# Step-major token order for the normalised activations in the S5 input projection (Norm with `steps`, and the product slices that read it)

A Trainium2 kernel in raw Bass, reviewed for correctness before it was run.

## The reference

~~~python
import math
import jax
import jax.numpy as jnp
from jax import lax
import numpy as np
D_MODEL = 1024
BATCH = 1
SEQ = 1024
DEPTH = 2
DEC_BATCH = 8
DEC_SEQ = 4
PAST_LEN = 4096
PAGE_SIZE = 128
N_MIXERS = 2
N_ATTN_LAYERS = (DEPTH + 1) // 2
N_SSM_LAYERS = DEPTH // 2
N_HEADS = 8
Q_LORA = 384
KV_LORA = 256
QK_NOPE = 64
QK_ROPE = 32
QK_HEAD = QK_NOPE + QK_ROPE
V_HEAD = 64
ROPE_THETA = 10000.0
Q_BLOCK = 128
D_SSM = D_MODEL
SSM_GROUP = 16
N_GROUPS = D_SSM // SSM_GROUP
SSM_STATE = 64
DT_MIN = 0.001
DT_MAX = 0.1
D_FF = 2816
CONV_W = 3
NORM_EPS = 1e-6
kernel_name = 'mla_s5_convffn_hybrid_step'
def rmsnorm(x, g):
    xf = x.astype(jnp.float32)
    y = xf * lax.rsqrt(jnp.mean(xf * xf, axis=-1, keepdims=True) + NORM_EPS)
    return (y * g.astype(jnp.float32)).astype(x.dtype)
def rope_tables(pos):
    inv = ROPE_THETA ** (-jnp.arange(QK_ROPE // 2, dtype=jnp.float32) * (2.0 / QK_ROPE))
    ang = pos.astype(jnp.float32)[:, None] * inv[None, :]
    return jnp.cos(ang), jnp.sin(ang)
def apply_rope(x, cos, sin):
    half = x.shape[-1] // 2
    xf = x.astype(jnp.float32)
    x1, x2 = xf[..., :half], xf[..., half:]
    return jnp.concatenate([x1 * cos - x2 * sin, x2 * cos + x1 * sin], axis=-1).astype(x.dtype)
def mla_queries_latents(h, pos, w_in, g_qlat, w_q_up, g_kvlat, g_qn):
    proj = h @ w_in
    cq = proj[..., :Q_LORA]
    ckv = proj[..., Q_LORA:Q_LORA + KV_LORA]
    kpe = proj[..., Q_LORA + KV_LORA:]
    q = (rmsnorm(cq, g_qlat) @ w_q_up).reshape(h.shape[:-1] + (N_HEADS, QK_HEAD))
    cos, sin = rope_tables(pos)
    q = jnp.concatenate([q[..., :QK_NOPE],
                         apply_rope(q[..., QK_NOPE:], cos[:, None, :], sin[:, None, :])], axis=-1)
    q = rmsnorm(q, g_qn)
    return q, rmsnorm(ckv, g_kvlat), apply_rope(kpe, cos, sin)
def mla_keys_values(ckv, kpe, w_kv_up, g_kn):
    kv = (ckv @ w_kv_up).reshape(ckv.shape[:-1] + (N_HEADS, QK_NOPE + V_HEAD))
    k_nope, v = kv[..., :QK_NOPE], kv[..., QK_NOPE:]
    k_pe = jnp.broadcast_to(kpe[..., None, :].astype(k_nope.dtype), k_nope.shape[:-1] + (QK_ROPE,))
    k = rmsnorm(jnp.concatenate([k_nope, k_pe], axis=-1), g_kn)
    return k, v
def causal_attend(q, k, v, q_pos, k_pos):
    s = jnp.einsum('...qhd,...khd->...hqk', q, k).astype(jnp.float32) * (QK_HEAD ** -0.5)
    mask = k_pos[None, :] <= q_pos[:, None]
    s = jnp.where(mask, s, jnp.finfo(jnp.float32).min)
    p = jax.nn.softmax(s, axis=-1).astype(v.dtype)
    return jnp.einsum('...hqk,...khd->...qhd', p, v)
def mla_prompt(h, proj_w, kv_w, w_out):
    b, s, _ = h.shape
    pos = jnp.arange(s)
    q, ckv, kpe = mla_queries_latents(h, pos, *proj_w)
    k, v = mla_keys_values(ckv, kpe, *kv_w)
    nb = s // Q_BLOCK
    qb = jnp.moveaxis(q.reshape(b, nb, Q_BLOCK, N_HEADS, QK_HEAD), 1, 0)
    pb = pos.reshape(nb, Q_BLOCK)
    ob = lax.map(lambda a: causal_attend(a[0], k, v, a[1], pos), (qb, pb))
    o = jnp.moveaxis(ob, 0, 1).reshape(b, s, N_HEADS * V_HEAD)
    return o @ w_out, ckv, kpe
def mla_sample(h, ckv_pool, kpe_pool, page_table, proj_w, kv_w, w_out):
    b, t, _ = h.shape
    past = page_table.shape[1] * PAGE_SIZE
    q_pos = past + jnp.arange(t)
    k_pos = jnp.arange(past + t)
    q, ckv, kpe = mla_queries_latents(h, q_pos, *proj_w)
    def one_sequence(a):
        pt, q1, c1, r1 = a
        c_all = jnp.concatenate([ckv_pool[pt].reshape(past, KV_LORA).astype(c1.dtype), c1], axis=0)
        r_all = jnp.concatenate([kpe_pool[pt].reshape(past, QK_ROPE).astype(r1.dtype), r1], axis=0)
        k, v = mla_keys_values(c_all, r_all, *kv_w)
        return causal_attend(q1, k, v, q_pos, k_pos)
    o = lax.map(one_sequence, (page_table, q, ckv, kpe)).reshape(b, t, N_HEADS * V_HEAD)
    return o @ w_out, ckv, kpe
def s5_mixer(h, s0_re, s0_im, w_in, log_dt, a_re, a_im, b_re, b_im, c_re, c_im, d_skip, w_out):
    f32 = jnp.float32
    bsz, t, _ = h.shape
    u = (h @ w_in).astype(f32).reshape(bsz, t, N_GROUPS, SSM_GROUP)
    dt = jnp.exp(log_dt.astype(f32))
    ar = a_re.astype(f32)
    ai = a_im.astype(f32)
    mag = jnp.exp(ar * dt)
    lr = mag * jnp.cos(ai * dt)
    li = mag * jnp.sin(ai * dt)
    den = ar * ar + ai * ai
    cr = ((lr - 1.0) * ar + li * ai) / den
    ci = (li * ar - (lr - 1.0) * ai) / den
    br = b_re.astype(f32)
    bi = b_im.astype(f32)
    bbr = cr[..., None] * br - ci[..., None] * bi
    bbi = cr[..., None] * bi + ci[..., None] * br
    xr = jnp.einsum('btgc,gpc->btgp', u, bbr)
    xi = jnp.einsum('btgc,gpc->btgp', u, bbi)
    s0r = s0_re.astype(f32)
    s0i = s0_im.astype(f32)
    xr = xr.at[:, 0].add(lr * s0r - li * s0i)
    xi = xi.at[:, 0].add(lr * s0i + li * s0r)
    a_r = jnp.broadcast_to(lr, xr.shape)
    a_i = jnp.broadcast_to(li, xi.shape)
    def combine(e1, e2):
        a1r, a1i, b1r, b1i = e1
        a2r, a2i, b2r, b2i = e2
        return (a1r * a2r - a1i * a2i, a1r * a2i + a1i * a2r,
                a2r * b1r - a2i * b1i + b2r, a2r * b1i + a2i * b1r + b2i)
    _, _, sr, si = lax.associative_scan(combine, (a_r, a_i, xr, xi), axis=1)
    y = (jnp.einsum('gcp,btgp->btgc', c_re.astype(f32), sr)
         - jnp.einsum('gcp,btgp->btgc', c_im.astype(f32), si)
         + d_skip.astype(f32).reshape(N_GROUPS, SSM_GROUP) * u)
    y = jax.nn.gelu(y.reshape(bsz, t, D_SSM)).astype(h.dtype)
    g = y @ w_out
    out = g[..., :D_MODEL] * jax.nn.sigmoid(g[..., D_MODEL:])
    return out, sr[:, -1].astype(s0_re.dtype), si[:, -1].astype(s0_im.dtype)
def conv_ffn(h, prev, w_up, conv_w, conv_b, w_down):
    u = h @ w_up
    t = u.shape[1]
    xp = jnp.concatenate([prev.astype(u.dtype), u], axis=1)
    c = conv_b
    for j in range(CONV_W):
        c = c + conv_w[j] * xp[:, j:j + t]
    val, gate = c[..., :D_FF], c[..., D_FF:]
    return (jax.nn.silu(gate) * val) @ w_down, xp[:, t:]
def setup_inputs(seed: int = 0) -> dict:
    key = jax.random.key(seed)
    ks = iter(jax.random.split(key, 48))
    f32 = jnp.float32
    def nrm(shape, scale):
        return scale * jax.random.normal(next(ks), shape, f32)
    def gain(shape):
        return 1.0 + 0.05 * jax.random.normal(next(ks), shape, f32)
    n_pages = PAST_LEN // PAGE_SIZE
    n_used = DEC_BATCH * n_pages
    n_pool = n_used + max(1, n_used // 4)
    na, ns = N_ATTN_LAYERS, N_SSM_LAYERS
    x_prompt = nrm((BATCH, SEQ, D_MODEL), 1.0)
    x_sample = nrm((DEC_BATCH, DEC_SEQ, D_MODEL), 1.0)
    cache_ckv = nrm((na, n_pool, PAGE_SIZE, KV_LORA), 1.0)
    cache_kpe = nrm((na, n_pool, PAGE_SIZE, QK_ROPE), 1.0)
    state_ssm_re = nrm((ns, DEC_BATCH, N_GROUPS, SSM_STATE), 0.5)
    state_ssm_im = nrm((ns, DEC_BATCH, N_GROUPS, SSM_STATE), 0.5)
    state_conv = nrm((DEPTH, DEC_BATCH, CONV_W - 1, 2 * D_FF), 1.0)
    page_table = jax.random.permutation(next(ks), n_pool)[:n_used].reshape(DEC_BATCH, n_pages).astype(jnp.int32)
    attn_norm = gain((na, D_MODEL))
    attn_w_in = nrm((na, D_MODEL, Q_LORA + KV_LORA + QK_ROPE), D_MODEL ** -0.5)
    attn_q_lat_norm = gain((na, Q_LORA))
    attn_w_q_up = nrm((na, Q_LORA, N_HEADS * QK_HEAD), Q_LORA ** -0.5)
    attn_kv_lat_norm = gain((na, KV_LORA))
    attn_w_kv_up = nrm((na, KV_LORA, N_HEADS * (QK_NOPE + V_HEAD)), KV_LORA ** -0.5)
    attn_q_norm = gain((na, QK_HEAD))
    attn_k_norm = gain((na, QK_HEAD))
    attn_w_out = nrm((na, N_HEADS * V_HEAD, D_MODEL), (N_HEADS * V_HEAD) ** -0.5)
    ssm_norm = gain((ns, D_MODEL))
    ssm_w_in = nrm((ns, D_MODEL, D_SSM), D_MODEL ** -0.5)
    ssm_log_dt = jax.random.uniform(next(ks), (ns, N_GROUPS, SSM_STATE), f32,
                                    minval=math.log(DT_MIN), maxval=math.log(DT_MAX))
    ssm_a_re = -0.5 + nrm((ns, N_GROUPS, SSM_STATE), 0.01)
    ssm_a_im = math.pi * jnp.arange(SSM_STATE, dtype=f32) + nrm((ns, N_GROUPS, SSM_STATE), 0.01)
    ssm_b_re = nrm((ns, N_GROUPS, SSM_STATE, SSM_GROUP), (2 * SSM_GROUP) ** -0.5)
    ssm_b_im = nrm((ns, N_GROUPS, SSM_STATE, SSM_GROUP), (2 * SSM_GROUP) ** -0.5)
    ssm_c_re = nrm((ns, N_GROUPS, SSM_GROUP, SSM_STATE), SSM_STATE ** -0.5)
    ssm_c_im = nrm((ns, N_GROUPS, SSM_GROUP, SSM_STATE), SSM_STATE ** -0.5)
    ssm_d = nrm((ns, D_SSM), 1.0)
    ssm_w_out = nrm((ns, D_SSM, 2 * D_MODEL), D_SSM ** -0.5)
    ffn_norm = gain((DEPTH, D_MODEL))
    ffn_w_up = nrm((DEPTH, D_MODEL, 2 * D_FF), D_MODEL ** -0.5)
    ffn_conv_w = nrm((DEPTH, CONV_W, 2 * D_FF), CONV_W ** -0.5)
    ffn_conv_b = nrm((DEPTH, 2 * D_FF), 0.01)
    ffn_w_down = nrm((DEPTH, D_FF, D_MODEL), D_FF ** -0.5)
    return {
        'x_prompt': x_prompt, 'x_sample': x_sample,
        'cache_ckv': cache_ckv, 'cache_kpe': cache_kpe,
        'state_ssm_re': state_ssm_re, 'state_ssm_im': state_ssm_im,
        'state_conv': state_conv, 'page_table': page_table,
        'attn_norm': attn_norm, 'attn_w_in': attn_w_in, 'attn_q_lat_norm': attn_q_lat_norm,
        'attn_w_q_up': attn_w_q_up, 'attn_kv_lat_norm': attn_kv_lat_norm, 'attn_w_kv_up': attn_w_kv_up,
        'attn_q_norm': attn_q_norm, 'attn_k_norm': attn_k_norm, 'attn_w_out': attn_w_out,
        'ssm_norm': ssm_norm, 'ssm_w_in': ssm_w_in, 'ssm_log_dt': ssm_log_dt,
        'ssm_a_re': ssm_a_re, 'ssm_a_im': ssm_a_im, 'ssm_b_re': ssm_b_re, 'ssm_b_im': ssm_b_im,
        'ssm_c_re': ssm_c_re, 'ssm_c_im': ssm_c_im, 'ssm_d': ssm_d, 'ssm_w_out': ssm_w_out,
        'ffn_norm': ffn_norm, 'ffn_w_up': ffn_w_up, 'ffn_conv_w': ffn_conv_w,
        'ffn_conv_b': ffn_conv_b, 'ffn_w_down': ffn_w_down,
    }
def reference(x_prompt, x_sample, cache_ckv, cache_kpe, state_ssm_re, state_ssm_im, state_conv, page_table,
              attn_norm, attn_w_in, attn_q_lat_norm, attn_w_q_up, attn_kv_lat_norm, attn_w_kv_up,
              attn_q_norm, attn_k_norm, attn_w_out,
              ssm_norm, ssm_w_in, ssm_log_dt, ssm_a_re, ssm_a_im, ssm_b_re, ssm_b_im,
              ssm_c_re, ssm_c_im, ssm_d, ssm_w_out,
              ffn_norm, ffn_w_up, ffn_conv_w, ffn_conv_b, ffn_w_down):
    xp, xs = x_prompt, x_sample
    bp = xp.shape[0]
    conv_zero = jnp.zeros((bp, CONV_W - 1, 2 * D_FF), xp.dtype)
    ssm_zero = jnp.zeros((bp, N_GROUPS, SSM_STATE), jnp.float32)
    ckv_p, kpe_p, ckv_s, kpe_s = [], [], [], []
    sre_p, sim_p, sre_s, sim_s = [], [], [], []
    conv_p, conv_s = [], []
    for i in range(DEPTH):
        j = i // N_MIXERS
        if i % N_MIXERS == 0:
            proj_w = (attn_w_in[j], attn_q_lat_norm[j], attn_w_q_up[j], attn_kv_lat_norm[j], attn_q_norm[j])
            kv_w = (attn_w_kv_up[j], attn_k_norm[j])
            mp, c_p, r_p = mla_prompt(rmsnorm(xp, attn_norm[j]), proj_w, kv_w, attn_w_out[j])
            ms, c_s, r_s = mla_sample(rmsnorm(xs, attn_norm[j]), cache_ckv[j], cache_kpe[j], page_table,
                                      proj_w, kv_w, attn_w_out[j])
            ckv_p.append(c_p)
            kpe_p.append(r_p)
            ckv_s.append(c_s)
            kpe_s.append(r_s)
        else:
            ssm_w = (ssm_w_in[j], ssm_log_dt[j], ssm_a_re[j], ssm_a_im[j], ssm_b_re[j], ssm_b_im[j],
                     ssm_c_re[j], ssm_c_im[j], ssm_d[j], ssm_w_out[j])
            mp, r_p, i_p = s5_mixer(rmsnorm(xp, ssm_norm[j]), ssm_zero, ssm_zero, *ssm_w)
            ms, r_s, i_s = s5_mixer(rmsnorm(xs, ssm_norm[j]), state_ssm_re[j], state_ssm_im[j], *ssm_w)
            sre_p.append(r_p)
            sim_p.append(i_p)
            sre_s.append(r_s)
            sim_s.append(i_s)
        xp = xp + mp
        xs = xs + ms
        ffn_w = (ffn_w_up[i], ffn_conv_w[i], ffn_conv_b[i], ffn_w_down[i])
        fp, cv_p = conv_ffn(rmsnorm(xp, ffn_norm[i]), conv_zero, *ffn_w)
        fs, cv_s = conv_ffn(rmsnorm(xs, ffn_norm[i]), state_conv[i], *ffn_w)
        conv_p.append(cv_p)
        conv_s.append(cv_s)
        xp = xp + fp
        xs = xs + fs
    return (xp, xs,
            jnp.stack(ckv_p), jnp.stack(kpe_p), jnp.stack(sre_p), jnp.stack(sim_p), jnp.stack(conv_p),
            jnp.stack(ckv_s), jnp.stack(kpe_s), jnp.stack(sre_s), jnp.stack(sim_s), jnp.stack(conv_s))
_drawn_inputs = setup_inputs
def setup_inputs(seed=0):
    import zlib
    import numpy as np
    out = dict(_drawn_inputs(seed))
    spreads = {}
    factors = {'cache_kpe': 3.773,
     'attn_q_lat_norm': 7.87,
     'attn_q_norm': 7.988,
     'attn_k_norm': 8.0,
     'ssm_a_re': 4.056,
     'ffn_conv_b': 5.606}
    for name, (base, spread) in spreads.items():
        noise = np.random.default_rng([zlib.crc32(name.encode()), seed]).standard_normal(out[name].shape)
        drawn = base * np.exp(spread * noise) if base else spread * noise
        out[name] = jnp.asarray(drawn.astype(out[name].dtype))
    for name, factor in factors.items():
        out[name] = (out[name] * factor).astype(out[name].dtype)
    return out
~~~

## The kernel before

This version passed the check below.

Parts that the change does not touch are left out, as marked.

~~~python
from contextlib import ExitStack
import numpy as np
import concourse.bass as bass
from concourse import mybir
F32 = mybir.dt.float32
F32R = mybir.dt.float32r
I32 = mybir.dt.int32
ACT = mybir.ActivationFunctionType
ALU = mybir.AluOpType
AXX = mybir.AxisListType.X
P = 128
DM, KT = 1024, 8
TP, NSEQ, NDEC = 1024, 8, 4
TS = NSEQ * NDEC
T = TP + TS
CH = 352
NCH = T // CH
EPS = 1e-6
H, QL, KVL, NOPE, ROPE, VH = 8, 384, 256, 64, 32, 64
QKH = NOPE + ROPE
PROJ = QL + KVL + ROPE
SCALE = float(QKH) ** -0.5
PAST, PAGE = 4096, 128
NPAGE = PAST // PAGE
NEG = -1.0e30
NB = TP // P + 1
# ... lines 27 to 40 left out
def project(nc, io, resid, consts, keep):
    ident = consts["ident"]
    qT, kT, v_all, qT_s, kT_s, c_new = (keep[n] for n in ("qT", "kT", "v_all", "qT_s", "kT_s", "c_new"))
    with ExitStack() as ctx:
        def sb(name, shape, dt=F32):
            return ctx.enter_context(nc.sbuf_tensor("pj_" + name, shape, dt))
        def ps(name, shape):
            return ctx.enter_context(nc.psum_tensor("pj_" + name, shape, F32))
        def sem(name):
            return ctx.enter_context(nc.semaphore("pj_" + name))
# ... lines 51 to 149 left out
        def _(pool):
            pool.wait_ge(wts_in, 16 * 6)
            pool.wait_ge(wq_in, 16)
            for k in range(QL // P):
                nc.gpsimd.tensor_scalar(w_q[:, k, :], w_q[:, k, :], g_q[:, k:k + 1], None, ALU.mult).then_inc(wq_scaled, 1)
            nc.gpsimd.tensor_tensor(g_qk[:, 2:3], g_qk[:, 0:1], g_qk[:, 1:2], ALU.mult).then_inc(wq_scaled, 1)
            def step(b):
                n = rows_of(b)
                pool.wait_ge(x_kept, b + 1)
                nc.gpsimd.tensor_copy(resid[:, :, cols(b)], xT[:, :, 0:n]).then_inc(x_stored, 1)
            staged(pool, step, 0, NB - 1, NB)
        @block.tensor
        def _(pe):
# ... lines 163 to 201 left out
            def keys_values(b):
# ... lines 203 to 210 left out
                mm.then_inc(kv_done, 1)
            def turn_heads(b, first, done):
                n = rows_of(b)
                for h in range(H):
                    mm = nc.tensor.transpose(turn[0:QKH, h, 0:n], qk[0:n, first + h, :], ident[0:n, 0:n])
                mm.then_inc(done, 1)
            def step(i):
# ... lines 218 to 221 left out
                if in_range(i, 2, NB):
                    pe.wait_ge(h_done, i - 1)
                    wait_at_least(pe, k_kept, i - 2)
                    pe.wait_ge(l_kept, i if in_range(i, 1, NB) else i - 1)
                    turn_heads(i - 2, 0, q_turned)
                if in_range(i, 1, NB):
# ... lines 228 to 325 left out
        def _(dve):
            dve.wait_ge(wts_in, 16 * 6)
            def scale_rows():
                for k in range(KT):
                    if k % (KT // 2) == 0:
                        dve.wait_ge(w_in_in[k // (KT // 2)], 16)
                    nc.vector.tensor_scalar(w_in[:, k, :], w_in[:, k, :], g_x[:, k:k + 1], None, ALU.mult).then_inc(w_scaled, 1)
            def block_scale(b):
                n = rows_of(b)
                dve.wait_ge(x_sq, b + 1)
                wait_at_least(dve, x_sd, b)
                nc.vector.tensor_scalar(stat[0:n, 1:2], stat[0:n, 0:1], 1.0 / DM, EPS, ALU.mult, ALU.add).then_inc(x_ms, 1)
            def block_inverse(b):
                n = rows_of(b)
                dve.wait_ge(x_sd, b + 1)
                wait_at_least(dve, pj_kept, b)
                nc.vector.reciprocal(stat[0:n, 3:4], stat[0:n, 2:3]).then_inc(x_rs, 1)
            def norm_latents(b):
                n = rows_of(b)
                dve.wait_ge(l_sq, b + 1)
                nc.vector.tensor_scalar(stat[0:n, 6:8], stat[0:n, 4:6], EPS, None, ALU.add).then_inc(l_ms, 1)
                dve.wait_ge(l_sd, b + 1)
                nc.vector.reciprocal(stat[0:n, 10:12], stat[0:n, 8:10])
# ... lines 349 to 370 left out
            def norm_heads(b):
# ... lines 372 to 390 left out
                dve.drain()
                nc.vector.tensor_scalar(stat_qk[0:n, 0, :], stat_qk[0:n, 2, :], EPS, None, ALU.add).then_inc(h_ms, 1)
            def scale_heads(b):
                n = rows_of(b)
# ... lines 395 to 397 left out
                nc.vector.tensor_tensor(qk[0:n, :, :], qk[0:n, :, :],
                                        stat_qk[0:n, 2, :].unsqueeze(2).to_broadcast([n, 2 * H, QKH]), ALU.mult).then_inc(h_done, 1)
            def step(i):
                if in_range(i, 1, NB):
# ... lines 402 to 420 left out
def make_constants(nc, ctx):
    ident = ctx.enter_context(nc.sbuf_tensor("ident", [P, P], F32))
    ones = ctx.enter_context(nc.sbuf_tensor("ones", [P, P], F32))
    cleared = ctx.enter_context(nc.semaphore("consts_cleared"))
# ... lines 425 to 433 left out
def attend_prompt(nc, consts, keep, o_all):
    ident, qT, kT, v_all = consts["ident"], keep["qT"], keep["kT"], keep["v_all"]
    NQ = TP // P
    with ExitStack() as ctx:
        def sb(name, shape, dt=F32):
            return ctx.enter_context(nc.sbuf_tensor("pa_" + name, shape, dt))
        def sem(name):
            return ctx.enter_context(nc.semaphore("pa_" + name))
# ... lines 442 to 448 left out
        scores = ctx.enter_context(nc.psum_tensor("pa_scores", [P, 2, TP], F32))
        turn = ctx.enter_context(nc.psum_tensor("pa_turn", [P, 2, 4, P], F32))
        out = ctx.enter_context(nc.psum_tensor("pa_out", [P, 2, 512], F32))
# ... lines 452 to 464 left out
        GT = sum(len(g) for g in groups)
# ... lines 466 to 481 left out
        def _(pe):
# ... lines 483 to 504 left out
            def values(h, i):
# ... lines 506 to 514 left out
                mm.then_inc(o_done, 1)
            def head(h, half, first):
                for i in range(NQ):
                    score(h, half, i)
# ... lines 519 to 531 left out
        def _(dve):
            dve.wait_ge(mask_made, 1)
            def row_top(h, i):
# ... lines 535 to 540 left out
                dve.drain()
                nc.vector.tensor_scalar(top[:, i % 2:i % 2 + 1], top[:, 2 + i % 2:3 + i % 2], -SCALE, None, ALU.mult).then_inc(top_done, 1)
            def keep_probsT(h, i):
                n = h * NQ + i
# ... lines 545 to 552 left out
            def keep_out(h, i):
                n = h * NQ + i
                dve.wait_ge(p_done, n + 1)
                nc.vector.reciprocal(inv[:, i % 4:i % 4 + 1], mass[:, i % 4:i % 4 + 1]).then_inc(mass_done, 1)
                dve.drain()
                dve.wait_ge(o_done, n + 1)
                nc.vector.tensor_scalar(o_all[:, i, bass.ds(h * VH, VH)], out[:, i % 2, 0:VH],
                                        inv[:, i % 4:i % 4 + 1], None, ALU.mult).then_inc(o_kept, 1)
            def head(h, first):
                for i in range(NQ):
                    row_top(h, i)
# ... lines 564 to 581 left out
        def _(act):
# ... lines 583 to 592 left out
            def keep_probsT(h, i):
                n = h * NQ + i
                for x, (j, m) in enumerate(groups[i]):
                    if (before[i] + x) % 2 == 1:
# ... lines 597 to 600 left out
                        nc.scalar.activation(probsT[:, i % 2, j:j + m, :], turn[:, 1, 0:m, :], ACT.Copy).then_inc(pt_kept, 1)
            def head(h, first):
                for i in range(NQ):
                    exponentials(h, i)
# ... lines 605 to 614 left out
def attend_cache(nc, io, consts, keep, o_new):
    ident, ones = consts["ident"], consts["ones"]
    qT_s, kT_s, c_new = keep["qT_s"], keep["kT_s"], keep["c_new"]
    QC = H * NDEC
    KK = KVL // P
    GP = 4
    NG = NPAGE // GP
    RG = 4
    HALF = H * NOPE // 2
    with ExitStack() as ctx:
        def sb(name, shape, dt=F32):
            return ctx.enter_context(nc.sbuf_tensor("ca_" + name, shape, dt))
        def ps(name, shape):
            return ctx.enter_context(nc.psum_tensor("ca_" + name, shape, F32))
        def sem(name):
            return ctx.enter_context(nc.semaphore("ca_" + name))
# ... lines 631 to 721 left out
        def stream(b, page, at):
            for p in range(NPAGE):
                if not isinstance(b, int) or b < NSEQ:
                    page(b, p)
                if p in at:
                    at[p](b)
        def behind(work, b, p):
            if p >= 2:
                work(b, p - 2)
# ... lines 731 to 758 left out
        def _(pool):
# ... lines 760 to 770 left out
            def page(b, p):
                if p % GP == 0:
# ... lines 773 to 775 left out
                    if not isinstance(g, int) or g >= RG:
                        pool.wait_ge(kpe_ss, g - RG + 1)
                    nc.gpsimd.tensor_tensor(kpe_sq[:, at, :, :], kpe[:, at, :, :], kpe[:, at, :, :], ALU.mult).then_inc(kpe_sqd, 1)
                if p == 0 and (not isinstance(b, int) or b >= 2):
                    pool.wait_ge(pv_done, b - 1)
# ... lines 781 to 950 left out
        def _(dve):
# ... lines 952 to 1006 left out
            def mean_square(b):
                if in_range(b, 1, NSEQ):
# ... lines 1009 to 1013 left out
                    dve.drain()
                    nc.vector.tensor_scalar(rms[:, 0, :, :], ssum[:, s, :, :], 1.0 / QKH, EPS, ALU.mult, ALU.add).then_inc(ms_done, 1)
            def scale_scores(b):
                if in_range(b, 1, NSEQ):
# ... lines 1018 to 1027 left out
            def row_top(b):
                if in_range(b, 1, NSEQ):
                    dve.wait_ge(top_turned, b)
                    nc.vector.tensor_reduce(top_row[:, :], misc[0:QC, 0:P], AXX, ALU.max)
                    dve.drain()
                    nc.vector.tensor_scalar(top_diag[:, :], ident[0:QC, 0:QC], top_row[:, 0:1], None, ALU.mult).then_inc(diag_done, 1)
            def shift(b):
                if in_range(b, 1, NSEQ):
# ... lines 1036 to 1038 left out
            def mean(b):
                if in_range(b, 2, NSEQ):
                    dve.wait_ge(pv_done, b - 1)
                    nc.vector.reciprocal(inv_mass[:, :], misc[0:QC, KVL:KVL + 1])
                    dve.drain()
                    nc.vector.tensor_scalar(mean_c[:, :], misc[0:QC, 0:KVL], inv_mass[:, 0:1], None, ALU.mult).then_inc(mean_done, 1)
            def step(b):
                if isinstance(b, int) and b == NSEQ:
# ... lines 1047 to 1051 left out
            nc.vector.tensor_copy(o_new[:, :], kn[0:TS, 0, 0, :]).then_inc(o_kept, 1)
def three_pass(nc, out, w_hi, w_lo, x_hi, x_lo, first, last):
    passes = ((w_hi, x_hi), (w_hi, x_lo), (w_lo, x_hi))
    for n, (w, x) in enumerate(passes):
        for c in range(NCH):
            mm = nc.tensor.matmul(out(c), w, x(c), start=(first and n == 0), stop=(last and n == 2))
    return mm
def chunk(c):
    return slice(c * CH, (c + 1) * CH)
def add_attention(nc, io, consts, resid, o_all, o_new):
    ident = consts["ident"]
    KO = H * VH // P
    with ExitStack() as ctx:
        def sb(name, shape, dt=F32):
            return ctx.enter_context(nc.sbuf_tensor("ao_" + name, shape, dt))
        def sem(name):
            return ctx.enter_context(nc.semaphore("ao_" + name))
# ... lines 1069 to 1073 left out
        turn = ctx.enter_context(nc.psum_tensor("ao_turn", [P, 2, KO, P], F32))
        acc = ctx.enter_context(nc.psum_tensor("ao_acc", [P, 2, NCH, 512], F32))
# ... lines 1076 to 1109 left out
                mm.then_inc(done, 1)
        @block.scalar
        def _(act):
            for b in range(NB):
                n = rows(b)
                act.wait_ge(turned, b + 1)
                nc.scalar.activation(oT_hi[:, :, b * P:b * P + n], turn[:, b % 2, :, 0:n], ACT.Copy).then_inc(hi_done, 1)
            act.wait_ge(w_in, 16)
            for k in range(KO):
                nc.scalar.activation(w_hi[:, k, :], w[:, k, :], ACT.Copy).then_inc(w_split, 1)
        @block.vector
        def _(dve):
            for b in range(NB):
                n = rows(b)
                dve.wait_ge(hi_done, b + 1)
                nc.vector.tensor_tensor(oT_lo[:, :, b * P:b * P + n], turn[:, b % 2, :, 0:n], oT_hi[:, :, b * P:b * P + n], ALU.subtract).then_inc(lo_done, 1)
            for k in range(KO):
                dve.wait_ge(w_split, k + 1)
                nc.vector.tensor_tensor(w_lo[:, k, :], w[:, k, :], w_hi[:, k, :], ALU.subtract).then_inc(w_low, 1)
            for m in range(KT):
                dve.wait_ge(done, m + 1)
                cur = resid[:, m, :].rearrange("p (c n) -> p c n", c=NCH)
                nc.vector.tensor_tensor(cur, cur, acc[:, m % 2, :, 0:CH], ALU.add).then_inc(added, 1)
class Norm:
    def __init__(self, nc, sem, consts, resid, gain, work, total, inv, spread, h_hi, h_lo):
        self.nc, self.consts, self.resid, self.gain, self.h_hi, self.h_lo = nc, consts, resid, gain, h_hi, h_lo
        self.work, self.total, self.inv, self.spread = work, total, inv, spread
        self.slots = work.shape[1]
        self.squared = sem("n_squared")
        self.summed = sem("n_summed")
        self.spread_done = sem("n_spread")
        self.ms_done = sem("n_ms")
        self.sd_done = sem("n_sd")
        self.scaled = sem("n_scaled")
        self.hi_done = sem("n_hi")
        self.lo_done = sem("n_lo")
    def on_tensor(self, pe):
        pe.wait_ge(self.summed, KT - 1)
        for c in range(NCH):
            self.nc.tensor.matmul(self.spread[:, c, 0:CH], self.consts["ones"][:, :], self.total[:, chunk(c)],
                                  start=True, stop=True).then_inc(self.spread_done, 1)
    def on_scalar(self, act, meanwhile=lambda: None):
        nc = self.nc
        for k in range(KT):
            if k >= self.slots:
                act.wait_ge(self.summed, max(1, k - self.slots))
            nc.scalar.activation(self.work[:, k % self.slots, 0:T], self.resid[:, k, :], ACT.Square).then_inc(self.squared, 1)
        meanwhile()
        for c in range(NCH):
            act.wait_ge(self.ms_done, c + 1)
            nc.scalar.activation(self.inv[:, chunk(c)], self.inv[:, chunk(c)], ACT.Sqrt).then_inc(self.sd_done, 1)
        for k in range(KT):
            act.wait_ge(self.scaled, k + 1)
            nc.scalar.activation(self.h_hi[:, k, :], self.work[:, k % self.slots, 0:T], ACT.Copy).then_inc(self.hi_done, 1)
    def on_vector(self, dve, meanwhile=lambda: None):
        nc = self.nc
        for k in range(1, KT):
            dve.wait_ge(self.squared, k + 1)
            before = self.work[:, 0, 0:T] if k == 1 else self.total
            if k >= 2:
                dve.wait_ge(self.summed, k - 1)
            nc.vector.tensor_tensor(self.total, before, self.work[:, k % self.slots, 0:T], ALU.add).then_inc(self.summed, 1)
        meanwhile()
        for c in range(NCH + 1):
            if c < NCH:
                dve.wait_ge(self.spread_done, c + 1)
                nc.vector.tensor_scalar(self.inv[:, chunk(c)], self.spread[:, c, 0:CH], 1.0 / DM, EPS,
                                        ALU.mult, ALU.add).then_inc(self.ms_done, 1)
            if c > 0:
                dve.wait_ge(self.sd_done, c)
                nc.vector.reciprocal(self.inv[:, chunk(c - 1)], self.inv[:, chunk(c - 1)])
        dve.drain()
        for k in range(KT + 1):
            if k < KT:
                if k >= self.slots:
                    dve.wait_ge(self.hi_done, k + 1 - self.slots)
                    dve.wait_ge(self.lo_done, k + 1 - self.slots)
                nc.vector.scalar_tensor_tensor(out=self.work[:, k % self.slots, 0:T], in0=self.resid[:, k, :], scalar=self.gain[:, k:k + 1],
                                               in1=self.inv, op0=ALU.mult, op1=ALU.mult).then_inc(self.scaled, 1)
            if k > 0:
                dve.wait_ge(self.hi_done, k)
                nc.vector.tensor_tensor(self.h_lo[:, k - 1, :], self.work[:, (k - 1) % self.slots, 0:T], self.h_hi[:, k - 1, :],
                                        ALU.subtract).then_inc(self.lo_done, 1)
DFF = 2816
NT = DFF // P
NU = 2 * NT
GJ = 2
NPAIR = NT // GJ
NDP = KT * NCH
def ffn(nc, io, consts, resid, layer):
    ident = consts["ident"]
    pre = f"f{layer}_"
    with ExitStack() as ctx:
        def sb(name, shape, dt=F32):
            return ctx.enter_context(nc.sbuf_tensor(pre + name, shape, dt))
        def sem(name):
            return ctx.enter_context(nc.semaphore(pre + name))
        gain = sb("gain", [P, KT])
        h_hi = sb("h_hi", [P, KT, T], F32R)
        h_lo = sb("h_lo", [P, KT, T], F32R)
        wu = sb("wu", [P, 2, KT, P])
        wu_hi = sb("wu_hi", [P, 2, KT, P], F32R)
        wu_lo = sb("wu_lo", [P, 2, KT, P], F32R)
# ... lines 1213 to 1224 left out
        up = ctx.enter_context(nc.psum_tensor(pre + "up", [P, 2, NCH, 512], F32))
        down = ctx.enter_context(nc.psum_tensor(pre + "down", [P, 2, 512], F32))
# ... lines 1227 to 1268 left out
        def _(sp):
            with nc.allow_non_contiguous_dma(reason="one gain vector"):
                sp.dma_start(gain[:, :], io["ffn_norm"][layer:layer + 1].rearrange("a (k p) -> p (a k)", p=P)).then_inc(gain_in, 16)
            def load_up(j, half):
                n = j * 2 + half
# ... lines 1274 to 1306 left out
        def _(pool):
# ... lines 1308 to 1315 left out
            low_up(0, 1)
            pool.wait_ge(norm.lo_done, KT)
            nc.gpsimd.memset(u_row[:, :, 0:2], 0.0).then_inc(zeroed, 1)
            def step(g):
# ... lines 1320 to 1331 left out
        def _(pe):
            norm.on_tensor(pe)
            def up_tile(j, half):
# ... lines 1335 to 1338 left out
                elif n == 1:
                    pe.wait_ge(norm.ms_done, NCH)
                for k in range(KT):
                    if isinstance(n, int) and n == 0:
                        pe.wait_ge(norm.lo_done, k + 1)
                    mm = three_pass(nc, lambda c: up[:, half, c, 0:CH], wu_hi[:, half, k, :], wu_lo[:, half, k, :],
                                    lambda c: h_hi[:, k, chunk(c)], lambda c: h_lo[:, k, chunk(c)], k == 0, k == KT - 1)
                mm.then_inc(up_done, 1)
            def down_pair(g):
                pe.wait_ge(a_lo_done, GJ * (g + 1))
# ... lines 1349 to 1385 left out
        def _(act):
            def high_up(j, half):
                n = j * 2 + half
                act.wait_ge(wu_in[half], 16 * (j + 1))
                if not isinstance(n, int) or n >= 2:
                    act.wait_ge(up_done, n - 1)
                nc.scalar.activation(wu_hi[:, half, :, :], wu[:, half, :, :], ACT.Copy).then_inc(wu_hi_done, 1)
            def high_down(g, jj):
# ... lines 1394 to 1397 left out
            def keep_tile(j, half):
                n = j * 2 + half
                t = j + half * NT
                act.wait_ge(up_done, n + 1)
                if not isinstance(j, int) or j >= 1:
                    act.wait_ge(a_lo_done if half == 0 else act_done, j)
                src = up[:, half, :, 0:CH]
                nc.scalar.activation(conv[:, half, :].rearrange("p (c n) -> p c n", c=NCH), src, ACT.Identity,
# ... lines 1406 to 1426 left out
            act.wait_ge(small_kept, len(small) + 1)
            act.wait_ge(norm.lo_done, KT)
            def step(g):
                if not tiles_in(g):
# ... lines 1431 to 1450 left out
        def _(dve):
# ... lines 1452 to 1457 left out
            def parts(j, half):
# ... lines 1459 to 1482 left out
                def far_new():
                    nc.vector.scalar_tensor_tensor(out=c_new, in0=u_new[:, half, :, 0:NDEC], scalar=w[0], in1=c_new,
                                                   op0=ALU.mult, op1=ALU.add).then_inc(conv_done, 1)
                return near, near_new, far, far_new
            def all_parts(j, half):
# ... lines 1488 to 1508 left out
            def add(g, x):
                dve.wait_ge(down_done, g * NDP + x + 1)
                cur = resid[:, x // NCH, chunk(x % NCH)]
                nc.vector.tensor_tensor(cur, cur, down[:, x % 2, 0:CH], ALU.add).then_inc(added, 1)
            def step(g):
                between = {}
# ... lines 1515 to 1537 left out
def write_out(nc, io, consts, resid):
    ident = consts["ident"]
    with ExitStack() as ctx:
        def sem(name):
            return ctx.enter_context(nc.semaphore("wo_" + name))
        rows = ctx.enter_context(nc.sbuf_tensor("wo_rows", [P, 4, DM], F32))
        turn = ctx.enter_context(nc.psum_tensor("wo_turn", [P, 4, DM], F32))
# ... lines 1545 to 1582 left out
L = 8
NK = TP // L
NKS = NK + NSEQ
GC, NST = 16, 64
NG = DM // GC
NPR = NG // 2
PK = KT // 2
GK = P // GC
TWO_PI = 2.0 * np.pi
PI_A = 6.28125
PI_B = float(np.float32(np.round((TWO_PI - PI_A) * 2.0 ** 21) / 2.0 ** 21))
PI_C = float(np.float32(TWO_PI - PI_A - PI_B))
ROUND = 1.5 * 2.0 ** 23
DT, AR, AI, MAG, TH, N1, R, HALF, SN, SH, LR1, DEN, CR, CI, X1, X2, LD = range(17)
MUL, ADD, SUB = ALU.mult, ALU.add, ALU.subtract
class Parameters:
    def __init__(self, nc, sb, sem, consts, turn, powers, b_bar, scratch):
        self.nc, self.consts, self.turn, self.powers, self.b_bar = nc, consts, turn, powers, b_bar
        self.natural = sb("natural", [NPR, 3, P])
# ... lines 1602 to 1633 left out
    def vector_steps(self, dve):
        nc = self.nc
        def tt(out, a, b, op):
            nc.vector.tensor_tensor(out, a, b, op)
            dve.drain()
        def ts(out, a, s1, op0, s2=None, op1=None):
            nc.vector.tensor_scalar(out, a, s1, s2, op0, op1) if op1 is not None else nc.vector.tensor_scalar(out, a, s1, None, op0)
            dve.drain()
        return tt, ts, lambda i: self.v[:, i, :]
    def arguments(self, dve):
# ... lines 1644 to 1660 left out
        ts(c(R), c(R), 3.1415925, ALU.min, -3.1415925, ALU.max)
        nc.vector.tensor_scalar(c(HALF), c(R), 0.5, None, MUL).then_inc(self.args_done, 1)
    def discrete(self, dve):
        nc, powers, b_bar, v = self.nc, self.powers, self.b_bar, self.v
# ... lines 1665 to 1710 left out
def s5_inputs(nc, io, consts, resid, u, powers, b_bar):
    ident = consts["ident"]
    NQ, QC = 4, DM // 4
    QG = QC // GC
    with ExitStack() as ctx:
        def sb(name, shape, dt=F32):
            return ctx.enter_context(nc.sbuf_tensor("si_" + name, shape, dt))
        def ps(name, shape):
            return ctx.enter_context(nc.psum_tensor("si_" + name, shape, F32))
        def sem(name):
            return ctx.enter_context(nc.semaphore("si_" + name))
        gain = sb("gain", [P, KT])
        h_hi = sb("h_hi", [P, KT, T], F32R)
        h_lo = sb("h_lo", [P, KT, T], F32R)
        w = sb("w", [P, KT, QC])
        w_hi = sb("w_hi", [P, 2, KT, QC], F32R)
        w_lo = sb("w_lo", [P, 2, KT, QC], F32R)
        rows = sb("rows", [P, QG, L, GC])
        new_rows = sb("new_rows", [TS, QC])
        new_slots = sb("new_slots", [NSEQ, QG, L, GC])
        flat = u[:, :, :].rearrange("p g k -> p (g k)")
        work = flat[:, 0:4 * T].rearrange("p (a t) -> p a t", a=4)
        total, inv = flat[:, 4 * T:5 * T], flat[:, 5 * T:6 * T]
        spread = ps("spread", [P, NCH, 512])
        up = ps("up", [P, 2, 512])
        turn = ps("turn", [P, 2, 512])
        turn_new = ps("turn_new", [P, 512])
        norm = Norm(nc, sem, consts, resid, gain, work, total, inv, spread, h_hi, h_lo)
        params = Parameters(nc, sb, sem, consts, turn_new, powers, b_bar,
                            flat[:, 6 * T:6 * T + 2 * NPR * GC].rearrange("p (a x c) -> p a x c", a=2, c=GC))
        gain_in = sem("gain_in")
        w_in = sem("w_in")
        w_hi_done = sem("w_hi_done")
        w_lo_done = sem("w_lo_done")
        cleared = sem("cleared")
        new_done = sem("new_done")
        new_kept = sem("new_kept")
        new_moved = sem("new_moved")
        up_done = sem("up_done")
        up_kept = sem("up_kept")
        turned = sem("turned")
        kept = sem("kept")
        new_turned = sem("new_turned")
        new_u = sem("new_u")
        block = ctx.enter_context(nc.Block())
        def move_new(sp, q):
            sp.wait_ge(new_kept, q + 1)
            if q == 0:
                sp.wait_ge(cleared, 1)
            else:
                sp.wait_ge(new_turned, q)
            for t in range(NDEC):
                sp.dma_start(new_slots[:, :, NDEC - 1 - t, :], new_rows[t:TS:NDEC, :].rearrange("p (g c) -> p g c", c=GC)).then_inc(new_moved, 16)
        @block.sync
        def _(sp):
            params.on_sync(sp, io)
            with nc.allow_non_contiguous_dma(reason="one gain vector"):
                sp.dma_start(gain[:, :], io["ssm_norm"].rearrange("a (k p) -> p (a k)", p=P)).then_inc(gain_in, 16)
            src = io["ssm_w_in"][0].rearrange("(k p) n -> p k n", p=P)
            for q in range(NQ):
# ... lines 1771 to 1780 left out
        def _(pool):
            nc.gpsimd.memset(new_slots[:, :, :, :], 0.0).then_inc(cleared, 1)
        @block.tensor
        def _(pe):
            params.on_tensor(pe)
            norm.on_tensor(pe)
            for q in range(NQ):
                pe.wait_ge(w_lo_done, q + 1)
                def product(out, cols):
                    n = 0
                    for k in range(KT):
                        if q == 0 and cols.start == TP:
                            pe.wait_ge(norm.lo_done, k + 1)
                        for a, b in ((h_hi, w_hi), (h_lo, w_hi), (h_hi, w_lo)):
                            mm = nc.tensor.matmul(out, a[:, k, cols], b[:, q % 2, k, :], start=(n == 0), stop=(n == 3 * KT - 1))
                            n += 1
                    return mm
                if q >= 1:
                    pe.wait_ge(up_kept, q * (L + 1) - 1)
                product(up[0:TS, 0, 0:QC], slice(TP, T)).then_inc(up_done, 1)
                for j in range(L):
                    n = q * (L + 1) + 1 + j
                    if n >= 2:
                        pe.wait_ge(up_kept, n - 1)
                    product(up[:, (1 + j) % 2, 0:QC], slice(j, TP, L)).then_inc(up_done, 1)
                pe.wait_ge(up_kept, (q + 1) * (L + 1))
                for b in range(QG // 4):
                    n = q * (QG // 4) + b
                    if n >= 2:
                        pe.wait_ge(kept, n - 1)
                    for g in range(4):
                        mm = nc.tensor.transpose(turn[:, n % 2, g * P:(g + 1) * P], rows[:, b * 4 + g, :, :], ident[:, :])
                    mm.then_inc(turned, 1)
                pe.wait_ge(new_moved, 16 * NDEC * (q + 1))
                if q >= 1:
                    pe.wait_ge(new_u, q)
                for g in range(QG):
                    mm = nc.tensor.transpose(turn_new[:, g * NSEQ:(g + 1) * NSEQ], new_slots[:, g, :, :],
                                             ident[0:NSEQ, 0:NSEQ])
                mm.then_inc(new_turned, 1)
        @block.scalar
        def _(act):
            def high(q):
                act.wait_ge(w_in, 16 * (q + 1))
                if q >= 2:
                    act.wait_ge(up_done, (q - 1) * (L + 1))
                nc.scalar.activation(w_hi[:, q % 2, :, :], w[:, :, :], ACT.Copy).then_inc(w_hi_done, 1)
            params.on_scalar(act)
            norm.on_scalar(act, lambda: high(0))
            for q in range(NQ):
                for j in range(-1, L):
                    n = q * (L + 1) + 1 + j
                    act.wait_ge(up_done, n + 1)
                    if j < 0:
                        if q >= 1:
                            act.wait_ge(new_moved, 16 * NDEC * q)
                        act.wait_ge(up_kept, n) if n else None
                        nc.scalar.activation(new_rows[:, :], up[0:TS, 0, 0:QC], ACT.Copy).then_inc(new_kept, 1)
                        act.wait_ge(new_kept, q + 1)
                        act.sem_inc(up_kept, 1)
                        continue
                    if j == 0 and q >= 1:
                        act.wait_ge(turned, q * (QG // 4))
                    nc.scalar.activation(rows[:, :, L - 1 - j, :], up[:, (1 + j) % 2, 0:QC].rearrange("p (g c) -> p g c", c=GC), ACT.Copy).then_inc(up_kept, 1)
                    if j == 2 and q + 1 < NQ:
                        high(q + 1)
        @block.vector
        def _(dve):
# ... lines 1849 to 1853 left out
            norm.on_vector(dve, lambda: low(0))
            dve.wait_ge(norm.lo_done, KT)
            params.discrete(dve)
            for q in range(NQ):
                if q + 1 < NQ:
                    low(q + 1)
                for b in range(QG // 4):
                    n = q * (QG // 4) + b
                    dve.wait_ge(turned, n + 1)
                    nc.vector.tensor_copy(u[:, 4 * n:4 * n + 4, 0:NK], turn[:, n % 2, :].rearrange("p (g k) -> p g k", g=4)).then_inc(kept, 1)
                dve.wait_ge(new_turned, q + 1)
                nc.vector.tensor_copy(u[:, QG * q:QG * (q + 1), NK:NKS],
                                      turn_new[:, 0:QG * NSEQ].rearrange("p (g b) -> p g b", g=QG)).then_inc(new_u, 1)
def s5_system(nc, io, consts, powers, b_bar, c_t, gain_t, toeplitz):
    ident = consts["ident"]
    CP = 8
    NC = NPR // CP
    with ExitStack() as ctx:
        def sb(name, shape, dt=F32):
            return ctx.enter_context(nc.sbuf_tensor("ss_" + name, shape, dt))
        def ps(name, shape):
            return ctx.enter_context(nc.psum_tensor("ss_" + name, shape, F32))
        def sem(name):
            return ctx.enter_context(nc.semaphore("ss_" + name))
# ... lines 1878 to 1906 left out
        SPAN = P - GC
# ... lines 1908 to 2020 left out
def s5_states(nc, io, consts, u, powers, gain_t, s, s_new):
    ident = consts["ident"]
    RUN = 16
    NRUN = NK // RUN
    OWN = 22
    with ExitStack() as ctx:
        def sb(name, shape, dt=F32):
            return ctx.enter_context(nc.sbuf_tensor("st_" + name, shape, dt))
        def ps(name, shape):
            return ctx.enter_context(nc.psum_tensor("st_" + name, shape, F32))
        def sem(name):
            return ctx.enter_context(nc.semaphore("st_" + name))
# ... lines 2033 to 2055 left out
        NQ = NG // 4
# ... lines 2057 to 2105 left out
        def _(pool):
# ... lines 2107 to 2110 left out
            recurrence(pool, nc.gpsimd, slice(OWN, NPR), t3[:, 0], t3[:, 1], w1[:, OWN // 2:], w2[:, OWN // 2:])
            nc.gpsimd.tensor_copy(end[:, :, NSEQ, OWN:], s[:, :, OWN:, NK]).then_inc(end_done, 1)
        @block.tensor
        def _(pe):
# ... lines 2115 to 2119 left out
            for q in range(NQ):
                if q == 3:
                    pe.wait_ge(s_kept, 2)
                if q >= 4:
                    pe.wait_ge(v_kept_act if q % 2 == 0 else v_kept_dve, 4 * ((q - 4) // 2 + 1))
                for i in range(4):
                    g = q * 4 + i
# ... lines 2127 to 2153 left out
        def _(dve):
# ... lines 2155 to 2196 left out
            recurrence(dve, nc.vector, slice(0, OWN), t1[:, :, 0:OWN, :], t2[:, :, 0:OWN, :], w1[:, 0:OWN // 2], w2[:, 0:OWN // 2])
            nc.vector.tensor_copy(end[:, :, NSEQ, 0:OWN], s[:, :, 0:OWN, NK]).then_inc(end_done, 1)
def s5_outputs(nc, consts, u, powers, c_t, toeplitz, s, s_new, spare):
    ident = consts["ident"]
    with ExitStack() as ctx:
        def sb(name, shape, dt=F32):
            return ctx.enter_context(nc.sbuf_tensor("sy_" + name, shape, dt))
        def ps(name, shape):
            return ctx.enter_context(nc.psum_tensor("sy_" + name, shape, F32))
        def sem(name):
            return ctx.enter_context(nc.semaphore("sy_" + name))
# ... lines 2208 to 2314 left out
def s5_gate(nc, io, resid, y_t):
    with ExitStack() as ctx:
        def sb(name, shape, dt=F32):
            return ctx.enter_context(nc.sbuf_tensor("sg_" + name, shape, dt))
        def sem(name):
            return ctx.enter_context(nc.semaphore("sg_" + name))
# ... lines 2321 to 2327 left out
        acc = ctx.enter_context(nc.psum_tensor("sg_acc", [P, 2, NCH, 512], F32))
# ... lines 2329 to 2350 left out
        def _(pe):
            for n in range(2 * KT):
                m, side = n // 2, n % 2
                pe.wait_ge(w_lo_done, n + 1)
                if m >= 1:
                    pe.wait_ge(*((sig_done, m) if side == 0 else (prod_done, m)))
                for k in range(KT):
                    if n == 0:
# ... lines 2359 to 2363 left out
        def _(act):
# ... lines 2365 to 2373 left out
            for m in range(KT):
                act.wait_ge(done, 2 * m + 1)
                if m >= 1:
                    act.wait_ge(prod_done, m)
                nc.scalar.activation(sig[:, :, :], acc[:, 0, :, 0:CH], ACT.Sigmoid).then_inc(sig_done, 1)
                if m + 1 < KT:
                    high(2 * m + 2)
                    high(2 * m + 3)
        @block.vector
        def _(dve):
# ... lines 2384 to 2391 left out
            for m in range(KT):
# ... lines 2393 to 2396 left out
                if m >= 1:
                    dve.wait_ge(added, m)
                nc.vector.tensor_tensor(prod[:, :, :], acc[:, 1, :, 0:CH], sig[:, :, :], ALU.mult).then_inc(prod_done, 1)
                dve.wait_ge(prod_done, m + 1)
                cur = resid[:, m, :].rearrange("p (c n) -> p c n", c=NCH)
# ... lines 2402 to 2404 left out
def s5_layer(nc, io, consts, resid, clear_semaphores):
    with ExitStack() as ctx:
        def sb(name, shape):
            return ctx.enter_context(nc.sbuf_tensor("s5_" + name, shape, F32))
# ... lines 2409 to 2413 left out
        with ExitStack() as inner:
            c_t = inner.enter_context(nc.sbuf_tensor("s5_c_t", [P, 2, NPR, GC], F32))
            toeplitz = inner.enter_context(nc.sbuf_tensor("s5_toeplitz", [P, NG, L, GC], F32))
            s_new = inner.enter_context(nc.sbuf_tensor("s5_s_new", [P, 2, NPR, NSEQ], F32))
            gains = ExitStack()
            gain_t = gains.enter_context(nc.sbuf_tensor("s5_gain_t", [P, NG, 2, NST], F32))
            s5_system(nc, io, consts, powers, b_bar, c_t, gain_t, toeplitz)
            with ExitStack() as held:
                s = held.enter_context(nc.sbuf_tensor("s5_s", [P, 2, NPR, 1 + NKS], F32))
# ... lines 2423 to 2426 left out
def build(nc, io):
    numbers = range(min(nc.free_semaphores), max(nc.free_semaphores) + 1)
    def clear_semaphores():
        with nc.Block() as block:
# ... lines 2431 to 2433 left out
    with ExitStack() as ctx:
        def sb(name, shape, stack=ctx):
            return stack.enter_context(nc.sbuf_tensor(name, shape, F32))
# ... lines 2437 to 2452 left out
        ffn(nc, io, consts, resid, 0)
        s5_layer(nc, io, consts, resid, clear_semaphores)
        clear_semaphores()
        ffn(nc, io, consts, resid, 1)
# ... lines 2457 to 2467 left out
def kernel(**inputs):
# ... lines 2469 to 2483 left out
    for name, value in arrays.items():
        io[name] = nc.dram_tensor(name, value.shape, mybir.dt.from_np(value.dtype), kind="ExternalInput").ap()
    for name, shape in outputs.items():
        io[name] = nc.dram_tensor(name, shape, F32, kind="ExternalOutput").ap()
# ... lines 2488 to 2500 left out
~~~

## The change

The S5 input projection multiplies, for each step j of an 8-token run, the tokens j, j+8, j+16 and so on, so the stationary operand was read with a stride of eight elements. The change lets `Norm` write its prompt columns in step-major order, so that each step's 128 tokens are contiguous and `product` takes `slice(j * NK, (j + 1) * NK)`. The inverse RMS is permuted once, while the reciprocal is taken, into the `total` buffer, which is free after the ones-matmul. The scaling instruction reads `resid` with the stride and writes `work` in the new order, and a second short instruction handles the 32 decode columns.

~~~diff
--- before.py
+++ after.py
@@ -1130,9 +1130,10 @@
                 dve.wait_ge(done, m + 1)
                 cur = resid[:, m, :].rearrange("p (c n) -> p c n", c=NCH)
                 nc.vector.tensor_tensor(cur, cur, acc[:, m % 2, :, 0:CH], ALU.add).then_inc(added, 1)
 class Norm:
-    def __init__(self, nc, sem, consts, resid, gain, work, total, inv, spread, h_hi, h_lo):
+    def __init__(self, nc, sem, consts, resid, gain, work, total, inv, spread, h_hi, h_lo, steps=None):
+        self.steps = steps
         self.nc, self.consts, self.resid, self.gain, self.h_hi, self.h_lo = nc, consts, resid, gain, h_hi, h_lo
         self.work, self.total, self.inv, self.spread = work, total, inv, spread
         self.slots = work.shape[1]
         self.squared = sem("n_squared")
@@ -1176,17 +1177,36 @@
                 nc.vector.tensor_scalar(self.inv[:, chunk(c)], self.spread[:, c, 0:CH], 1.0 / DM, EPS,
                                         ALU.mult, ALU.add).then_inc(self.ms_done, 1)
             if c > 0:
                 dve.wait_ge(self.sd_done, c)
-                nc.vector.reciprocal(self.inv[:, chunk(c - 1)], self.inv[:, chunk(c - 1)])
+                if self.steps is None:
+                    nc.vector.reciprocal(self.inv[:, chunk(c - 1)], self.inv[:, chunk(c - 1)])
+                else:
+                    n, first = self.steps, (c - 1) * CH // self.steps
+                    dve.wait_ge(self.spread_done, NCH)
+                    stop = min(c * CH, TP)
+                    nc.vector.reciprocal(self.total[:, 0:TP].rearrange("p (j k) -> p k j", j=n)[:, first:stop // n, :],
+                                         self.inv[:, (c - 1) * CH:stop].rearrange("p (k j) -> p k j", j=n))
+                    if stop < c * CH:
+                        nc.vector.reciprocal(self.total[:, stop:c * CH], self.inv[:, stop:c * CH])
         dve.drain()
         for k in range(KT + 1):
             if k < KT:
                 if k >= self.slots:
                     dve.wait_ge(self.hi_done, k + 1 - self.slots)
                     dve.wait_ge(self.lo_done, k + 1 - self.slots)
-                nc.vector.scalar_tensor_tensor(out=self.work[:, k % self.slots, 0:T], in0=self.resid[:, k, :], scalar=self.gain[:, k:k + 1],
-                                               in1=self.inv, op0=ALU.mult, op1=ALU.mult).then_inc(self.scaled, 1)
+                if self.steps is None:
+                    nc.vector.scalar_tensor_tensor(out=self.work[:, k % self.slots, 0:T], in0=self.resid[:, k, :], scalar=self.gain[:, k:k + 1],
+                                                   in1=self.inv, op0=ALU.mult, op1=ALU.mult).then_inc(self.scaled, 1)
+                else:
+                    by_step = "p (j k) -> p j k"
+                    nc.vector.scalar_tensor_tensor(out=self.work[:, k % self.slots, 0:TP].rearrange(by_step, j=self.steps),
+                                                   in0=self.resid[:, k, 0:TP].rearrange("p (k j) -> p j k", j=self.steps),
+                                                   scalar=self.gain[:, k:k + 1],
+                                                   in1=self.total[:, 0:TP].rearrange(by_step, j=self.steps), op0=ALU.mult, op1=ALU.mult)
+                    nc.vector.scalar_tensor_tensor(out=self.work[:, k % self.slots, TP:T], in0=self.resid[:, k, TP:T],
+                                                   scalar=self.gain[:, k:k + 1], in1=self.total[:, TP:T],
+                                                   op0=ALU.mult, op1=ALU.mult).then_inc(self.scaled, 1)
             if k > 0:
                 dve.wait_ge(self.hi_done, k)
                 nc.vector.tensor_tensor(self.h_lo[:, k - 1, :], self.work[:, (k - 1) % self.slots, 0:T], self.h_hi[:, k - 1, :],
                                         ALU.subtract).then_inc(self.lo_done, 1)
@@ -1734,9 +1754,9 @@
         spread = ps("spread", [P, NCH, 512])
         up = ps("up", [P, 2, 512])
         turn = ps("turn", [P, 2, 512])
         turn_new = ps("turn_new", [P, 512])
-        norm = Norm(nc, sem, consts, resid, gain, work, total, inv, spread, h_hi, h_lo)
+        norm = Norm(nc, sem, consts, resid, gain, work, total, inv, spread, h_hi, h_lo, steps=L)
         params = Parameters(nc, sb, sem, consts, turn_new, powers, b_bar,
                             flat[:, 6 * T:6 * T + 2 * NPR * GC].rearrange("p (a x c) -> p a x c", a=2, c=GC))
         gain_in = sem("gain_in")
         w_in = sem("w_in")
@@ -1801,9 +1821,9 @@
                 for j in range(L):
                     n = q * (L + 1) + 1 + j
                     if n >= 2:
                         pe.wait_ge(up_kept, n - 1)
-                    product(up[:, (1 + j) % 2, 0:QC], slice(j, TP, L)).then_inc(up_done, 1)
+                    product(up[:, (1 + j) % 2, 0:QC], slice(j * NK, (j + 1) * NK)).then_inc(up_done, 1)
                 pe.wait_ge(up_kept, (q + 1) * (L + 1))
                 for b in range(QG // 4):
                     n = q * (QG // 4) + b
                     if n >= 2:
~~~

## The check

The check is the build for the chip, then a run in the instruction-level simulator with its race detector on. The run must end, and the outputs must be finite and agree with the reference within bounds. The ways it can end:

A. it passes
B. a data race: two accesses to the same memory (SBUF, PSUM or DRAM) that nothing orders, a PSUM bank conflict among them
C. a semaphore race: a wait that different increments can meet, or an increment or clear that is not ordered with a wait and can change what the wait sees
D. deadlock or hang: instructions wait on each other for ever, whether the build finds the cycle, the simulator stops, or the run times out
E. NaN or inf turns up in an output or on the way
F. wrong values: finite, but they differ from the reference by more than the check allows
G. a read of memory that was never written or still holds another tile's data, or an access out of bounds
H. the build refuses the kernel: no space, an operand or instruction that the hardware rules do not allow, or a check of the builder such as low-precision accumulation
I. the chip stops the program with an error

## The review, before the run

**Reuse of `total` (most consequential).** `total` held the sum of squares, which PE reads in three matmuls, each with `.then_inc(self.spread_done, 1)`. The new reciprocal scatters over all of `total`, so it needs all three reads finished, not just the one for its chunk. `dve.wait_ge(self.spread_done, NCH)` stands before the write. PE issues the three matmuls after `summed` reaches 7 and waits on nothing from DVE in between, so waiting for 3 at c=1 cannot form a cycle. The unchanged code already waits for 3 at c=2. The earlier DVE writes of `total` are ordered through `summed`, PE and `spread_done`.

**Index arithmetic of the reciprocal.** CH=352, TP=1024, n=8.
- c=1: `first`=0, `stop`=352, k range 0:44, source `inv[0:352]` = 44×8.
- c=2: `first`=44, `stop`=704, k range 44:88, source 352 = 44×8.
- c=3: `first`=88, `stop`=1024, k range 88:128, source `inv[704:1024]` = 320 = 40×8. Then `stop < 1056`, so columns 1024:1056 are copied straight.

Together these write every column of `total` once. Position j·128+k receives 1/inv[8k+j]. Each source chunk lies inside the chunk whose Sqrt was awaited by `dve.wait_ge(self.sd_done, c)`.

**RAW on `total`.** The scaling instructions read `total` on the same engine. The `dve.drain()` after the loop is kept and stands between the writes and the reads. The old path relied on the same drain for `inv`.

**Scaling.** `out` and `in1` are `p (j k) -> p j k`, and `in0` is `p (k j) -> p j k`. All are [128, 8, 128] with two free dimensions, so no partition is stepped. work[j·128+k] = resid[8k+j]·gain·total[j·128+k], in the same operation order as before, so the values are the same numbers permuted. The decode columns TP:T keep their order.

**The two scaling instructions and one increment.** This place deserves the least trust. The 1024-column instruction carries no increment; only the 32-column one does `.then_inc(self.scaled, 1)`. ACT then reads `work[:, k % self.slots, 0:T]` after `scaled >= k+1`. This is sound if an increment on a later DVE instruction implies that the earlier one has finished. The Trainium skill's page "PSUM — Partial Sum Buffer" calls the VectorE queue strict FIFO, and its VectorE page says an op does not start until the previous pipe has emptied. Neither instruction reads what the other writes, so the stale same-engine read described on that page does not arise. DVE's own later read of `work` for `h_lo` follows `hi_done`, which passes through ACT. One increment per k is kept: `scaled` still reaches 8 and ACT waits 1 to 8.

**Slot reuse of `work`.** The waits on `hi_done` and `lo_done` at `k + 1 - self.slots` precede both instructions, so ACT's and DVE's reads of the old contents are over.

**Consumers.** `h_hi` and `h_lo` are written over 0:T elementwise, so they inherit the new order. `product(..., slice(j * NK, (j + 1) * NK))` with NK=128 and j≤7 selects tokens 8k+j, exactly what `slice(j, TP, L)` selected, and the output partition is still k. `cols.start == TP` still marks only the decode product: the other starts are 0 to 896. That product runs first at q=0 and waits for `lo_done` up to 8, covering the rest.

**Aliasing with `u`.** `total` occupies columns 4224:5280 of `flat`, and the parameter scratch starts at 6336. DVE overwrites this area with `u` only after `dve.wait_ge(norm.lo_done, KT)`. The last readers of `total` are DVE instructions finished before that.

**Other users of Norm.** `ffn` does not use the step-major slices, and the default `steps=None` preserves the old path for it.

**Build rules.** There is no new buffer, semaphore or PSUM bank. Shapes match and the fp32r operands still come from the same casting instructions. The stationary slice becomes contiguous, still 128 columns.

Chances: A 89%, B 4%, C 1%, D 1%, E 1%, F 2%, G 1%, H 1%, I 0%.

Forecast: A

## The result

The version passed the check. It also gave the right result on a Trainium2 chip.

## An earlier try

An earlier version of this change failed with a data race:

~~~text
RaceCondition: Single-core race (core 0)
WRITE(s5_u) without proper synchronization with prior op READ(s5_u) which is PE instruction #10335, but this WRITE is only synchronized with PE instructions through #10334.
Prior Instruction I-15990 :  PE Matmult out=[dt.float32@si_spread_set+1024:[[1536, 128], [1, 352]]] in=[dt.float32@s5_u_set+4928:[[8704, 128], [1, 352]], dt.float32@ones_set:[[128, 128], [1, 128]]] start_tensor_calc=True stop_tensor_calc=True tile_size=(128, 128) tile_position=(0, 0)  update:S[si_n_spread]++1
Current Instruction I-17248 : DVE Reciprocal wait:S[si_n_sd]>=1 out=[dt.float32@s5_u_set+4224:[[8704, 128], [1, 44], [128, 8]]] in=[dt.float32@s5_u_set+5280:[[8704, 128], [1, 352]]] 
~~~

From that version to this one:

~~~diff
--- before.py
+++ after.py
@@ -1176,18 +1176,19 @@
                 dve.wait_ge(self.spread_done, c + 1)
                 nc.vector.tensor_scalar(self.inv[:, chunk(c)], self.spread[:, c, 0:CH], 1.0 / DM, EPS,
                                         ALU.mult, ALU.add).then_inc(self.ms_done, 1)
             if c > 0:
                 dve.wait_ge(self.sd_done, c)
                 if self.steps is None:
                     nc.vector.reciprocal(self.inv[:, chunk(c - 1)], self.inv[:, chunk(c - 1)])
                 else:
                     n, first = self.steps, (c - 1) * CH // self.steps
+                    dve.wait_ge(self.spread_done, NCH)
                     stop = min(c * CH, TP)
                     nc.vector.reciprocal(self.total[:, 0:TP].rearrange("p (j k) -> p k j", j=n)[:, first:stop // n, :],
                                          self.inv[:, (c - 1) * CH:stop].rearrange("p (k j) -> p k j", j=n))
                     if stop < c * CH:
                         nc.vector.reciprocal(self.total[:, stop:c * CH], self.inv[:, stop:c * CH])
         dve.drain()
         for k in range(KT + 1):
             if k < KT:
                 if k >= self.slots:
~~~

## Which parts matter

Each of these was run through the same check:

- the change without its part at lines 1187 to 1188 (from `nc.vector.scalar_tensor_tensor(out=self.work[:, k % self.slots, 0:T], `) of the kernel before: gave wrong values ("output 0 (1, 1024, 1024): relative error 6.210e-01 (under 2e-2 is asked for); farthest at (0, 556, 7): 4.224636077880859 for -3.545569658279419 / output 1 (8, 4, 1024): relative error 3.949e-01 (under 2e-2 is asked for); farthest at (3, 2, 65): 7.806549549102783 for 3.5424580574035645 / output 2 (1, 1, 1024, 256): relative error 1.836e-06 (under 2e-2 is asked for); farthest at (0, 0, 351, 202): 4.028785705566406 for 4.028810501098633")
- the change without its part at lines 1738 to 1738 (from `norm = Norm(nc, sem, consts, resid, gain, work, total, inv, spread, h_`) of the kernel before: gave wrong values ("output 0 (1, 1024, 1024): relative error 2.985e-01 (under 2e-2 is asked for); farthest at (0, 1021, 182): 1.6192667484283447 for -1.593805193901062 / output 1 (8, 4, 1024): relative error 2.809e-05 (under 2e-2 is asked for); farthest at (5, 3, 929): 0.8550527095794678 for 0.8558249473571777 / output 2 (1, 1, 1024, 256): relative error 1.836e-06 (under 2e-2 is asked for); farthest at (0, 0, 351, 202): 4.028785705566406 for 4.028810501098633")

## Why

**The wait before the scatter into `total` decides the case.** PE reads `total` in three matmuls, one per chunk of 352 columns, and each does `.then_inc(self.spread_done, 1)`. The old reciprocal worked in place on one chunk of `inv` and never wrote `total`.

The new one writes `self.total[:, 0:TP].rearrange("p (j k) -> p k j", j=n)[:, first:stop // n, :]`. On trip c=1 the k range is 0:44 for all eight j, with a step of 128. That writes 0–43, 128–171 and 256–299 in chunk 0. It also writes 384–427, 512–555 and 640–683 in chunk 1, and 768–811 and 896–939 in chunk 2.

Without the added wait, DVE has by then waited for `spread_done` of 1 on trip c=0 and of 2 on trip c=1. Two of the three reads are therefore ordered and the third is not. `dve.wait_ge(self.sd_done, c)` adds nothing for the third, because the first Sqrt depends only on the first `ms_done`.

The earlier try, without `dve.wait_ge(self.spread_done, NCH)`, failed exactly there. The tool names a DVE Reciprocal waiting on `S[si_n_sd]>=1`, against a PE matmul whose input starts at `s5_u_set+4928`. That is 4224 + 704, the start of chunk 2. The tool says the write is synchronised with PE only through #10334, one instruction before the reader. The added line closes this.

The wait cannot form a cycle. PE waits once, for `summed` of KT - 1, and then issues all three matmuls with no wait on DVE between them.

**Index arithmetic.** The k ranges are 0:44, 44:88 and 88:128. The last source stops at 1024, and a separate reciprocal fills 1024:1056. Every column of `total` is written once, and column j·128+k holds the inverse for token 8k+j.

**Scaling must match the reciprocal.** With `steps` set, `inv` keeps the square root and `total` holds its reciprocal. The run without the new scaling part multiplies by the unreciprocated `inv` and leaves tokens in natural order. It gave relative errors of 6.210e-01 in output 0 and 3.949e-01 in output 1. Decode columns are not permuted, so the error in output 1 fits the missing reciprocal.

**Order must match the slices.** In the run without `steps=L`, `Norm` writes natural order while `product` reads `slice(j * NK, (j + 1) * NK)`. Row k of step j then takes token 128j+k in place of 8k+j. Output 0 was wrong at 2.985e-01, while output 1 stayed at 2.809e-05, because the decode slice TP:T is the same in both orders.

**The two scaling instructions.** Only the 32-column one does `.then_inc(self.scaled, 1)`, and ACT reads all of 0:T after it. The race detector accepted this, and the chip gave the right result. `scaled` still rises once per k, to 8.

**Not settled.** Three variants were not run: without the `dve.drain()` between the reciprocals and the scaling, with an increment on the large scaling instruction, and with the old strided slice while `steps=L` is kept. No timing is shown, so nothing here says that the contiguous operand is faster.

## On a chip

The version gave the right result on a Trainium2 chip, so little is left open. One right run does not prove that the 32-column instruction's increment always covers the 1024-column one before it: the Trainium skill's page "VectorE: DVE Perf Modes" calls the flush between Vector ops a start-to-start gap rather than a data-visibility fence, and adds that an op that is not held starts earlier.

## The review in hindsight

The forecast was right. The deciding step was the first one: the scatter "needs all three reads finished, not just the one for its chunk", paired with the line that waits for NCH. The earlier try confirms that this line is what separates a pass from a race. The review also checked that the wait cannot form a cycle, and it counted the three k ranges, though it says that columns 1024:1056 are "copied straight" where the code takes their reciprocal.

Two points were weaker. It did not say which matmul would have been left unordered on trip c=1; counting the waits of 1 and 2 shows that it is the third.

On the two scaling instructions it said that "an op does not start until the previous pipe has emptied". That is stronger than the page it cites, which excepts ops that are not held. The conclusion that one increment suffices agrees with the race detector and the chip run, but the stated ground does not carry it fully.

It named the pair of scaling instructions as the place deserving least trust. The place that had actually failed was the reuse of `total`, which it had listed first.

## What to carry to other kernels

When a chunk-by-chunk in-place step becomes a permuted write into another buffer, list the columns that one trip writes and wait for every reader of that whole range, not for the reader with the same chunk number. Count which increments the waits already passed cover on the first trip, since a later trip may be safe by accident. A change of order has a producing side and a consuming side: trace one token through both, and use an unpermuted tail such as the decode columns to tell an order error from a value error.
